# A change to a kernel

A Trainium2 kernel in raw Bass. Each change is traced through the code before it is run; then its result is given, and at the end why.

## The inputs

From the reference program:

~~~python
D_MODEL = 1024
BATCH = 1
SEQ = 256
DEPTH = 1
MIX_WIDTH = D_MODEL
HEAD_DIM = 64
A_WIDTH = D_MODEL // 4
B_WIDTH = D_MODEL // 2
C_WIDTH = D_MODEL // 4
A_HEADS = A_WIDTH // HEAD_DIM
B_HEADS = B_WIDTH // HEAD_DIM
C_GROUPS = C_WIDTH // HEAD_DIM
IN_COLS = 2 * A_WIDTH + 3 * B_WIDTH + 2 * C_WIDTH
CHUNK = 128
MOBA_BLOCK = 256
MOBA_TOPK = 3
Q_BLK = 64
CONV_WIDTH = 31
MEM_LEN = 256
X_HEADS = 4
X_HEAD_DIM = D_MODEL // X_HEADS
D_FF = 4 * D_MODEL
EPS = 1e-6
DEPTH_2 = 2
N_MIXERS = 3
GRID_W = 64
Q_BLOCK = 128
D_FF_2 = 2816
FFN_RES = 0.5
DIFF_HEAD_DIM = 64
DIFF_HEADS = D_MODEL // (2 * DIFF_HEAD_DIM)
ROPE_THETA = 500000.0
ROPE_DIMS = DIFF_HEAD_DIM // 4
NA_HEAD_DIM = 64
NA_HEADS = D_MODEL // NA_HEAD_DIM
NA_WIN_H = 8
NA_WIN_W = 16
GQA_HEAD_DIM = 64
GQA_Q_HEADS = D_MODEL // GQA_HEAD_DIM
GQA_KV_HEADS = GQA_Q_HEADS // 4
AXIAL_THETA = 10000.0
N_A = len(range(0, DEPTH_2, N_MIXERS))
N_B = len(range(1, DEPTH_2, N_MIXERS))
_drawn_inputs = setup_inputs
def setup_inputs(seed=0):
    out = dict(first_inputs(seed))
    for name, value in second_inputs(seed + 1).items():
        if name != "x":
            out[name + "_2"] = value
    return out
def setup_inputs(seed=0):
    import zlib
    import numpy as np
    out = dict(_drawn_inputs(seed))
    spreads = {}
    factors = {'gate_ln_g': 10.465,
     'gate_ln_b': 21.841,
     'b_s': 16.519,
     'conv_gn_b': 12.221,
     'na_rpb_2': 5.675,
     'b_dw': 3.172,
     'conv_gn_g': 2.922,
     'diff_lambda_2': 2.835}
    for name, (base, spread) in spreads.items():
        noise = np.random.default_rng([zlib.crc32(name.encode()), seed]).standard_normal(out[name].shape)
        drawn = base * np.exp(spread * noise) if base else spread * noise
        out[name] = __import__('jax').numpy.asarray(drawn.astype(out[name].dtype))
    for name, factor in factors.items():
        out[name] = (out[name] * factor).astype(out[name].dtype)
    return out
~~~

## The kernel

This version passes the check below. Parts that the changes do not touch are left out, as marked.

~~~python
from contextlib import ExitStack
import numpy as np
import concourse.bass as bass
from concourse import mybir
F32 = mybir.dt.float32
F32R = mybir.dt.float32r
ACT = mybir.ActivationFunctionType
ALU = mybir.AluOpType
AX_X = mybir.AxisListType.X
P = 128
D = 1024
S = 256
KT = D // P
TT = S // P
EPS = 1e-6
NSLOT = 3
CH = 2048
# ... lines 18 to 23 left out
C_RELU = C_CROSS + 8
C_LAYER = C_RELU + 2 * RELU_BLOCKS
PER_LAYER = 2 * 3 * GLU_BLOCKS + 16
N_CHUNKS = C_LAYER + 2 * PER_LAYER
def c_layer(layer):
    c = C_LAYER + layer * PER_LAYER
    return c, c + 3 * GLU_BLOCKS, c + 3 * GLU_BLOCKS + 16
ATT = {
    "moba": dict(units=8, u0=0, e0=0, per_out=2, scale=0.125, parts=1, steps=10),
    "cross": dict(units=4, u0=8, e0=4, per_out=1, scale=1.0 / 16, parts=1, steps=6),
    "diff": dict(units=8, u0=12, e0=8, per_out=1, scale=0.125, parts=2, steps=11),
    "near": dict(units=16, u0=20, e0=16, per_out=2, scale=0.125, parts=1, steps=18),
}
PLAN = {
    "moba": ("g0 a0 K0 glu K1 taps0 K2 taps1 K3 taps2 V0 taps3 V1 conv_mean V2 conv_var V3 conv_out "
             "u0 w0 gate_norm q0 gate_scale k0 v0 mix q1 0 k1 1 v1 mix_out 2 3 o0 4 o3 5 6 o1 7 8 9 o2"),
    "cross": "q0 q1 0 q2 1 q3 2 3 o0 4 o1 5 o2 o3",
    "diff": ("q0 k0 rot0 v0 rot4 lambda q1 0 k1 rot1 1 v1 rot5 q2 2 k2 rot2 3 v2 rot6 q3 4 k3 rot3 5 v3 rot7 "
             "6 o0 7 o1 8 o2 9 10 o3"),
    "near": "q0 k0 v0 q1 0 k1 1 v1 2 q2 3 k2 4 v2 5 6 q3 7 k3 8 v3 9 10 11 o0 12 o1 13 14 o2 15 16 17 o3",
}
STAGES = {"moba": (C_MIX, 0), "cross": (C_CROSS, 18), "diff": (c_layer(0)[1], 22), "near": (c_layer(1)[1], 34)}
def plan(kind):
    c, n = STAGES[kind]
    for word in PLAN[kind].split():
        if len(word) == 2 and word[0].isalpha():
            yield word[0], int(word[1]), c, n
            c += 1
            n += word[0] != "o"
        elif word.isdigit():
            yield "step", int(word), None, None
        else:
            name = word.rstrip("0123456789")
            yield name, int(word[len(name):] or 0), None, None
LAM_INIT = 0.8 - 0.6 * float(np.exp(-0.3 * 0))
def shape_tables():
    t = np.arange(S)
    q = np.arange(P)
    dist = np.zeros((P, TT, S), np.float32)
    for tt in range(TT):
        d = (tt * P + q)[:, None] - t[None, :]
        dist[:, tt] = np.where(d >= 0, d, FAR)
# ... lines 66 to 86 left out
def build(nc, w, table, out):
    with ExitStack() as ctx:
# ... lines 89 to 98 left out
        yT = (sb("yT_hi", [P, KT, S], F32R), sb("yT_lo", [P, KT, S], F32R))
        hid = (sb("hid_hi", [P, 2, S], F32R), sb("hid_lo", [P, 2, S], F32R))
        qT = sb("qT", [P, KT, S])
# ... lines 102 to 106 left out
        uT = big[:, 2 * CH:2 * CH + 512]
# ... lines 108 to 110 left out
        bias = big[:, :].rearrange("p (h j c) -> p h j c", h=16, j=6)
        conv_in = qT[:, 4:7, :].rearrange("p a b -> p (a b)")[:, 0:2 * 286].rearrange("p (i t) -> p i t", i=2)
        b_mix = kT[:, 4:6, :]
# ... lines 114 to 118 left out
        att_bias = sb("att_bias", [P, 2, 512])
        prob = sb("prob", [P, 2, 512])
        probT = sb("probT", [P, 2, 512])
        expd = t1[:, :, :]
        ws_raw = att_bias[:, 0, :].rearrange("p (h t) -> p h t", h=4)
# ... lines 124 to 140 left out
        neg_top = sb("neg_top", [P, 2, 4])
        denom = sb("denom", [P, 2, 4])
        inv_denom = sb("inv_denom", [P, 2, 4])
        ln_s = sb("ln_s", [P, 8])
        hraw = t1[:, 0, 0:512]
        gate = t1[:, 0, 512:1024]
# ... lines 147 to 152 stand in the diff
        ps = ctx.enter_context(nc.psum_tensor("ps", [P, 8, 512], F32))
        landed = [sem(f"chunk_landed_{s}") for s in range(NSLOT)]
        hi_done, lo_done, used = sem("hi_done"), sem("lo_done"), sem("chunk_used")
        gains_in = [sem("gain_post_in"), sem("gain_pre_in")]
        x_in, mem_in, tab_in, small_in = sem("x_in"), sem("mem_in"), sem("tab_in"), sem("small_in")
# ... lines 158 to 162 left out
        b_evac = sem("b_evac")
        gate_done, hraw_done, hid_hi, hid_lo = (sem(n) for n in ("gate_done", "hraw_done", "hid_hi_done", "hid_lo_done"))
        s_ready, m_ready, e_ready, p_ready, t_ready, pt_ready, o_ready, o_hi, o_lo = (
            sem(n) for n in ("scores_ready", "max_ready", "exp_ready", "prob_ready", "probT_turned", "probT_ready",
                             "out_ready", "out_hi", "out_lo"))
        rot_ready, rope_mul, rope_done = sem("rot_ready"), sem("rope_mul"), sem("rope_done")
        sub_sq_done, sub_r, sub_on, sub_turned = (sem(n) for n in ("sub_sq", "sub_r", "sub_on", "sub_turned"))
        v_centered, v_sq, v_r, v_normed, mix_ready, ya_raw, glu_ready, conv_done = (
            sem(n) for n in ("v_centered", "v_sq", "v_r", "v_normed", "mix_ready", "ya_raw", "glu_ready", "conv_done"))
        cm_ready, c_centered, c_sq, c_var, c_root, c_norm, c_silu, yc_hi, yc_lo, ya_hi, ya_lo = (
            sem(n) for n in ("conv_mean", "conv_centered", "conv_sq", "conv_var", "conv_root", "conv_norm",
                             "conv_silu", "yc_hi", "yc_lo", "ya_hi", "ya_lo"))
        lam_dot, lam_exp, lam_ready, bias_masked = sem("lam_dot"), sem("lam_exp"), sem("lam_ready"), sem("bias_masked")
        dve_link, act_link, pool_link = sem("dve_link"), sem("act_link"), sem("pool_link")
        def linker(eng, link_sem):
            count = [0]
            def link(ins):
                count[0] += 1
                ins.then_inc(link_sem, 1)
                eng.wait_ge(link_sem, count[0])
# ... lines 183 to 188 stand in the diff
            return ps[:, 4 + (part if kind == "diff" else u % 2), :]
        PT_BANK, OUT_BANK = 6, 7
        NORM_LAST = [C_CROSS - 1, C_RELU - 1, C_LAYER - 1]
        for layer in range(2):
            f1, c_att, f2 = c_layer(layer)
# ... lines 194 to 204 left out
        def _(sp):
            def load(c, src, dims=KT):
# ... lines 207 to 209 left out
                sp.dma_start(raw[:, slot, :].rearrange("p (k n) -> p k n", k=dims), src).then_inc(landed[slot], 16)
            def load_in_loop(c0, i, per, j, src, dims=KT):
                slot = (c0 + j) % NSLOT
                sp.wait_ge(lo_done, i * per + (c0 + j - NSLOT + 1))
                sp.dma_start(raw[:, slot, :].rearrange("p (k n) -> p k n", k=dims), src).then_inc(landed[slot], 16)
# ... lines 215 to 224 left out
            def load_stage(kind, sources, norm):
                for name, digit, c, _ in plan(kind):
                    if c is None:
                        continue
                    m, at = sources[name]
                    if name == "o":
                        load(c, m[256 * digit:256 * digit + 256, :].rearrange("(k p) n -> p k n", p=P), 2)
                    else:
                        load(c, wcols(m, at + 256 * digit, 256))
                    if name == "q" and kind == "diff":
                        load_bias(32 * digit, 32)
                    if kind == "moba" and c == 2:
                        load_pre_gain(1)
                load_gains(norm)
            def load_bias(p0, n):
                sp.wait_ge(o_lo, ATT["diff"]["e0"])
                rpb = w["na_rpb_2"]
                for p in range(p0, p0 + n):
                    r, c = p // 64, p % 64
                    sp.dma_start(bias[p:p + 1], bass.AP(rpb.tensor, (5 - r) * 31 + 15 - c, [[465, 16], [31, 6], [1, 64]])
# ... lines 245 to 250 left out
            load_stage("moba", dict(g=(w_in, 2304), a=(w_in, 2048), u=(w_in, 0), w=(w_in, 256), q=(w_in, 512),
                                    k=(w_in, 1024), v=(w_in, 1536), K=(w_xkv, 0), V=(w_xkv, D),
                                    o=(w["w_out"][0], 0)), 0)
            load_stage("cross", dict(q=(w["w_xq"][0], 0), o=(w["w_xo"][0], 0)), 1)
# ... lines 255 to 286 left out
        def _(pool):
            link = linker(pool, pool_link)
# ... lines 289 to 303 left out
            ):
                pool.dma_start(dst, src).then_inc(small_in, 16)
# ... lines 306 to 339 left out
            for u in range(8):
                pool.wait_ge(sub_sq_done, TT * (u + 1))
                link(pool.tensor_scalar(sub_stat[:, u % 2, 2:4], sub_stat[:, u % 2, 0:2], EPS, None, ALU.add))
# ... lines 343 to 346 left out
            for h in range(16):
                pool.tensor_tensor(bias[:, h], bias[:, h],
                                   window.rearrange("p (j c) -> p j c", j=1).broadcast_to([P, 6, 64]),
                                   ALU.add).then_inc(bias_masked, 1)
# ... lines 351 to 353 left out
        def _(act):
            link = linker(act, act_link)
            def split(c):
                if c >= N_CHUNKS:
                    return
                slot = c % NSLOT
                act.wait_ge(landed[slot], 16 * (c // NSLOT + 1))
                if c >= NSLOT:
                    act.wait_ge(used, c - NSLOT + 1)
                act.copy(w_hi[:, slot, :], raw[:, slot, :]).then_inc(hi_done, 1)
            def split_in_loop(c, i, per):
                if isinstance(i, int):
                    return split(c + i * per)
# ... lines 367 to 369 left out
                act.copy(w_hi[:, slot, :], raw[:, slot, :]).then_inc(hi_done, 1)
            def squares(n, src, src_ready):
                for t in range(TT):
# ... lines 373 to 378 left out
                    act.activation(dump, src[:, t, :], ACT.Square, scale=1.0 / 32,
                                   accum_out=ssq[:, k:k + 1]).then_inc(sq_pre, 1)
            def turned_hi(n, dst, bank=4):
                for b in range(4):
                    t, k0 = b // 2, 4 * (b % 2)
                    act.wait_ge(turned, 4 * n + b + 1)
                    act.copy(dst[0][:, k0:k0 + 4, t * P:(t + 1) * P],
                             ps[:, bank + b, :].rearrange("p (k s) -> p k s", k=4)).then_inc(h_hi, 1)
            def norm(j):
                for t in range(TT):
# ... lines 389 to 393 left out
                    act.activation(t1[:, t, :], ps[:, 2 * t:2 * t + 2, :].rearrange("p a b -> p (a b)"), ACT.Square,
                                   scale=1.0 / 32, accum_out=ssq[:, k:k + 1]).then_inc(sq_post, 1)
                if j < N_NORMS - 1:
                    squares(2 + j, x, lambda t: act.wait_ge(x_new, TT * j + t + 1))
                    turned_hi(2 + j, hT)
            def attention_step(kind, s):
                a = ATT[kind]
                n_units, u0, per, parts = a["units"], a["u0"], a["per_out"], a["parts"]
                if kind == "diff" and s >= 3:
# ... lines 403 to 408 stand in the diff
                    if u >= 2:
                        act.wait_ge(o_ready, u0 + u - 1)
                    act.copy(probT[:, u % 2, :], ps[:, PT_BANK, :]).then_inc(pt_ready, 1)
                if kind != "diff" and s >= 2 and (s - 2) % per == per - 1:
                    u = s - 2
                    act.wait_ge(o_ready, u0 + u + 1)
                    if kind == "cross":
                        act.copy(yT[0][:, 2 * u:2 * u + 2, :],
                                 ps[:, OUT_BANK, :].rearrange("p (a s) -> p a s", a=2)).then_inc(o_hi, 1)
# ... lines 418 to 437 stand in the diff
                    if u >= 2:
                        act.wait_ge(sub_on, u - 1)
                    for t in range(TT):
                        if u or t:
                            act.wait_ge(sub_sq_done, TT * u + t)
                        act.activation(sub_dump[:, 0, 0:P], ps[:, OUT_BANK, t * P:(t + 1) * P], ACT.Square,
                                       scale=P ** -0.5, accum_out=sub_stat[:, u % 2, t:t + 1]
                                       ).then_inc(sub_sq_done, 1)
            def other_step(name):
# ... lines 447 to 449 left out
                if name == "conv_out":
                    act.wait_ge(c_var, 1)
                    act.wait_ge(const_set, 2)
                    act.activation(glu_a, ps[:, 3, :], ACT.Sqrt, bias=eps_col[:, 0:1]).then_inc(c_root, 1)
                    act.wait_ge(c_norm, 1)
                    for i in range(2):
                        act.activation(glu_a[:, 256 * i:256 * i + 256], sig[:, 256 * i:256 * i + 256], ACT.Silu,
                                       scale=par[:, 64 + i:65 + i], bias=par[:, 66 + i:67 + i]).then_inc(c_silu, 1)
                    act.wait_ge(c_silu, 2)
                    act.copy(yT[0][:, 6:8, :], glu_a.rearrange("p (a s) -> p a s", a=2)).then_inc(yc_hi, 1)
                if name == "gate_norm":
                    for t in range(TT):
                        act.wait_ge(v_centered, t + 1)
                        act.activation(prob[:, t, 0:256], va[:, t, :], ACT.Square, scale=1.0 / 16,
# ... lines 464 to 470 stand in the diff
            def product_out(kind, name, digit, n):
                bank = b_bank(n)
                tiles = slice(2 * digit, 2 * digit + 2)
                if name == "g":
                    ins = act.activation(sig, bank, ACT.Sigmoid)
                elif name == "a":
                    ins = act.copy(glu_a, bank)
                elif name == "u":
                    ins = act.activation(uT, bank, ACT.Gelu)
                elif name == "w":
                    link(act.activation(va[:, 0, :], bank[:, 0:256], ACT.Gelu, accum_out=ln_s[:, 0:1]))
                    ins = act.activation(va[:, 1, :], bank[:, 256:512], ACT.Gelu, accum_out=ln_s[:, 1:2])
                elif name in "vV":
                    dst = vv if name == "v" else vm
                    ins = act.copy(dst[:, :, 256 * digit:256 * digit + 256], bank.rearrange("p (t d) -> p t d", t=TT))
                else:
                    dst = {"q": qT, "k": kT, "K": kmT}[name]
# ... lines 488 to 503 stand in the diff
            squares(1, mem_rows, lambda t: act.wait_ge(mem_in, 16))
            turned_hi(0, hT)
            turned_hi(1, yT, 0)
            stage("moba")
            norm(0)
            stage("cross")
# ... lines 510 to 512 left out
            split(C_RELU + NSLOT)
            act.wait_ge(hraw_done, 1)
            act.copy(hid[0][:, :, :], hraw.rearrange("p (a s) -> p a s", a=2)).then_inc(hid_hi, 1)
            with act.Fori(0, (RELU_BLOCKS - 1) // 3) as i:
                for j in range(3):
# ... lines 518 to 524 left out
                    act.copy(hid[0][:, :, :], hraw.rearrange("p (a s) -> p a s", a=2)).then_inc(hid_hi, 1)
                    split_in_loop(c0 + NSLOT + 2 * j + 1, i, 6)
            split(C_LAYER - 1 + NSLOT)
            norm(2)
            def gated(c0, f):
# ... lines 530 to 532 left out
                split(c0 + NSLOT)
                split(c0 + 1 + NSLOT)
                act.wait_ge(hraw_done, b0 + 1)
                act.copy(hid[0][:, :, :], hraw.rearrange("p (a s) -> p a s", a=2)).then_inc(hid_hi, 1)
                def step(i):
# ... lines 538 to 545 left out
                    act.copy(hid[0][:, :, :], hraw.rearrange("p (a s) -> p a s", a=2)).then_inc(hid_hi, 1)
                    split_in_loop(c + NSLOT + 2, i, 3)
                with act.Fori(0, GLU_BLOCKS - 2) as i:
                    step(i)
                step(GLU_BLOCKS - 2)
                split(c0 + 3 * GLU_BLOCKS - 1 + NSLOT)
            for layer, kind in enumerate(("diff", "near")):
# ... lines 553 to 560 left out
        def _(dve):
            link = linker(dve, dve_link)
            def split(c):
                if c >= N_CHUNKS:
                    return
                slot = c % NSLOT
                dve.wait_ge(hi_done, c + 1)
                dve.tensor_tensor(w_lo[:, slot, :], raw[:, slot, :], w_hi[:, slot, :],
                                  ALU.subtract).then_inc(lo_done, 1)
# ... lines 570 to 576 left out
            def scale_rows(n, src, dst):
                for t in range(TT):
# ... lines 579 to 582 left out
                    dve.scalar_tensor_tensor(dst[:, t, :], src[:, t, :], rstd[:, k:k + 1], gain[:, 1, :],
                                             ALU.mult, ALU.mult).then_inc(normed, 1)
# ... lines 585 to 591 left out
            def norm(j):
                for t in range(TT):
# ... lines 594 to 597 left out
                    dve.scalar_tensor_tensor(t1[:, t, :], ps[:, 2 * t:2 * t + 2, :].rearrange("p a b -> p (a b)"),
                                             rstd[:, k:k + 1], gain[:, 0, :], ALU.mult, ALU.mult).then_inc(t1_post, 1)
                    dve.wait_ge(t1_post, TT * j + t + 1)
                    dve.scalar_tensor_tensor(x[:, t, :], t1[:, t, :], half.get(j, 1.0), x[:, t, :],
                                             ALU.mult, ALU.add).then_inc(x_new, 1)
# ... lines 603 to 605 left out
            for c in range(NSLOT):
                split(c)
# ... lines 608 to 612 left out
            dve.tensor_scalar(sub_gain[:, :], sub_gain[:, :], 1.0 - LAM_INIT, None, ALU.mult)
# ... lines 614 to 616 left out
            turned_lo(1, yT, 0)
            def conv_taps(k0, k1):
                for k in range(k0, k1):
                    for i in range(2):
                        acc = sig[:, 256 * i:256 * i + 256]
                        tap = par[:, 2 * k + i:2 * k + i + 1]
                        if k == 0:
                            dve.tensor_scalar(acc, conv_in[:, i, 0:S], tap, par[:, 62 + i:63 + i],
                                              ALU.mult, ALU.add).then_inc(conv_done, 1)
                        else:
                            dve.wait_ge(conv_done, 2 * (k - 1) + i + 1)
                            dve.scalar_tensor_tensor(acc, conv_in[:, i, k:k + S], tap, acc,
                                                     ALU.mult, ALU.add).then_inc(conv_done, 1)
            def other_step(name, digit):
                if name == "glu":
                    dve.wait_ge(b_evac, 2)
                    dve.wait_ge(const_set, 3)
                    dve.tensor_tensor(conv_in[:, :, 30:30 + S], glu_a.rearrange("p (i s) -> p i s", i=2),
                                      sig.rearrange("p (i s) -> p i s", i=2), ALU.mult).then_inc(glu_ready, 1)
                    dve.wait_ge(glu_ready, 1)
                    dve.wait_ge(par_ready, 2)
                if name == "taps":
                    conv_taps(8 * digit, min(8 * digit + 8, 31))
# ... lines 640 to 642 left out
                if name == "conv_out":
                    dve.wait_ge(c_root, 1)
                    link(dve.reciprocal(glu_a, glu_a))
                    dve.tensor_tensor(sig, sig, glu_a, ALU.mult).then_inc(c_norm, 1)
                    dve.wait_ge(yc_hi, 1)
                    dve.tensor_tensor(yT[1][:, 6:8, :], glu_a.rearrange("p (a s) -> p a s", a=2), yT[0][:, 6:8, :],
                                      ALU.subtract).then_inc(yc_lo, 1)
                if name == "gate_norm":
                    dve.wait_ge(b_evac, 12)
                    link(dve.tensor_scalar(ln_s[:, 2:4], ln_s[:, 0:2], 1.0 / 256, None, ALU.mult))
# ... lines 653 to 655 left out
                if name == "gate_scale":
                    for t in range(TT):
                        dve.wait_ge(v_r, t + 1)
                        link(dve.scalar_tensor_tensor(va[:, t, :], va[:, t, :], ln_s[:, 6 + t:7 + t], ln_g,
                                                      ALU.mult, ALU.mult))
# ... lines 661 to 670 stand in the diff
                    for j in range(2):
                        dve.tensor_tensor_reduce(sub_out[:, j, 0:64], lam_rows[:, 2 * j, :],
                                                 lam_rows[:, 2 * j + 1, :], 1.0, 0.0, ALU.mult, ALU.add,
                                                 lam[:, j:j + 1]).then_inc(lam_dot, 1)
                    dve.wait_ge(lam_exp, 1)
                    link(dve.tensor_tensor(lam[:, 5:6], lam[:, 3:4], lam[:, 2:3], ALU.subtract))
# ... lines 677 to 683 stand in the diff
                def scores_max(s):
                    b = s % 2
                    dve.wait_ge(s_ready, u0 + s + 1)
                    if s >= 2:
                        dve.wait_ge(e_ready, u0 + s - 1)
                    if kind == "moba":
                        slope = 2.0 ** -(s + 1)
                        link(dve.scalar_tensor_tensor(att_bias[:, b, :], dist, -slope / a["scale"],
                                                      score_bank(kind, s, 0),
                                                      ALU.mult, ALU.add))
                        src = att_bias[:, b, :].rearrange("p (j s) -> p j s", j=n)
                    elif kind == "near":
                        if s == 0:
                            dve.wait_ge(bias_masked, 16)
                        for t in range(TT):
                            ins = dve.scalar_tensor_tensor(
                                att_bias[:, b, 256 * t:256 * t + 256].rearrange("p (j c) -> p j c", j=4),
                                score_bank(kind, s, 0)[:, 256 * t:256 * t + 256].rearrange("p (j c) -> p j c", j=4),
                                a["scale"],
                                bias[:, s, 2 - 2 * t:6 - 2 * t, :], ALU.mult, ALU.add)
                        link(ins)
                        src = att_bias[:, b, :].rearrange("p (j s) -> p j s", j=n)
                    elif parts == 2:
                        src = ps[:, 4:6, :].rearrange("p a (j s) -> p (a j) s", j=2)
                    else:
                        src = score_bank(kind, s, 0).rearrange("p (j s) -> p j s", j=n)
                    link(dve.tensor_reduce(top[:, b, 0:n], src, AX_X, ALU.max))
                    dve.tensor_scalar(neg_top[:, b, 0:n], top[:, b, 0:n],
                                      -1.0 if kind == "near" else -a["scale"], None, ALU.mult).then_inc(m_ready, 1)
                def normalise(u):
                    b = u % 2
                    dve.wait_ge(e_ready, u0 + u + 1)
                    link(dve.reciprocal(inv_denom[:, b, 0:n], denom[:, b, 0:n]))
                    if u >= 2:
                        dve.wait_ge(t_ready, u0 + u - 1)
                    if parts == 2:
                        link(dve.tensor_scalar(inv_denom[:, b, 2:4], inv_denom[:, b, 2:4], lam[:, 4:5], None, ALU.mult))
                    for t in range(TT):
                        ins = dve.tensor_scalar(prob[:, b, 256 * t:256 * t + 256], expd[:, b, 256 * t:256 * t + 256],
                                                inv_denom[:, b, t:t + 1], None, ALU.mult)
                    if parts == 2:
                        link(ins)
                        for t in range(TT):
                            dst = prob[:, b, 256 * t:256 * t + 256]
                            ins = dve.scalar_tensor_tensor(dst, expd[:, b, 512 + 256 * t:768 + 256 * t],
                                                           inv_denom[:, b, 2 + t:3 + t], dst, ALU.mult, ALU.add)
                    ins.then_inc(p_ready, 1)
                def sub_norm(u):
                    dve.wait_ge(sub_r, u + 1)
                    if u >= 2:
                        dve.wait_ge(sub_turned, u - 1)
                    for t in range(TT):
                        ins = dve.scalar_tensor_tensor(sub_out[:, u % 2, t * P:(t + 1) * P],
                                                       ps[:, OUT_BANK, t * P:(t + 1) * P],
                                                       sub_stat[:, u % 2, 2 + t:3 + t], sub_gain[:, :],
                                                       ALU.mult, ALU.mult)
                    ins.then_inc(sub_on, 1)
                def out_lo(u):
                    if u % per != per - 1:
                        return
                    e = u // per
                    dve.wait_ge(o_hi, a["e0"] + e + 1)
                    bank = ps[:, OUT_BANK, :]
                    if kind == "diff":
                        tiles, src = slice(u, u + 1), bank[:, 256:512].rearrange("p (a s) -> p a s", a=1)
                    elif kind == "cross":
                        tiles, src = slice(2 * u, 2 * u + 2), bank.rearrange("p (a s) -> p a s", a=2)
                    else:
# ... lines 752 to 771 stand in the diff
                dve.wait_ge(hid_hi, n)
                dve.tensor_tensor(hid[1][:, :, :], hraw.rearrange("p (a s) -> p a s", a=2), hid[0][:, :, :],
                                  ALU.subtract).then_inc(hid_lo, 1)
            def rope(j):
                order = [d for name, d, _, _ in plan("diff") if name == "rot"].index(j)
                dst = (qT, kT)[j // 4][:, 2 * (j % 4):2 * (j % 4) + 2, :]
                sin2, cos2 = (m.rearrange("p (a s) -> p a s", a=1).broadcast_to([P, 2, S]) for m in (sin, cos))
                part = rope_t.rearrange("p (a s) -> p a s", a=2)
# ... lines 780 to 782 left out
                dve.tensor_tensor(part, ps[:, 2 + order % 2, :].rearrange("p (a s) -> p a s", a=2), sin2,
                                  ALU.mult).then_inc(rope_mul, 1)
                link(dve.tensor_tensor(dst, dst, cos2, ALU.mult))
                dve.wait_ge(rope_mul, order + 1)
                dve.tensor_tensor(dst, dst, part, ALU.add).then_inc(rope_done, 1)
            stage("moba")
            norm(0)
            stage("cross")
            norm(1)
            dve.wait_ge(gate_done, 1)
            dve.scalar_tensor_tensor(hraw, ps[:, 4, :], 0.0, gate, ALU.max, ALU.mult).then_inc(hraw_done, 1)
            split(C_RELU + NSLOT)
            hidden_lo(1)
            with dve.Fori(0, (RELU_BLOCKS - 1) // 3) as i:
                for j in range(3):
# ... lines 798 to 800 left out
                    dve.scalar_tensor_tensor(hraw, ps[:, 4, :], 0.0, gate,
                                             ALU.max, ALU.mult).then_inc(hraw_done, 1)
# ... lines 803 to 805 left out
            split(C_LAYER - 1 + NSLOT)
            norm(2)
            def gated(c0, f):
                b0 = g0 = RELU_BLOCKS + GLU_BLOCKS * f
                split(c0 + NSLOT)
                dve.wait_ge(gate_done, g0 + 1)
                dve.wait_ge(used, c0 + 2)
                dve.tensor_tensor(hraw, gate, ps[:, 5, :], ALU.mult).then_inc(hraw_done, 1)
                split(c0 + 1 + NSLOT)
                hidden_lo(b0 + 1)
                def step(i):
# ... lines 817 to 821 left out
                    dve.tensor_tensor(hraw, gate, ps[:, 5, :], ALU.mult).then_inc(hraw_done, 1)
# ... lines 823 to 825 left out
                with dve.Fori(0, GLU_BLOCKS - 2) as i:
                    step(i)
                step(GLU_BLOCKS - 2)
                split(c0 + 3 * GLU_BLOCKS - 1 + NSLOT)
            for layer, kind in enumerate(("diff", "near")):
# ... lines 831 to 838 left out
        def _(pe):
# ... lines 840 to 849 left out
            def rows_product(src, tiles, slot, width, banks, first, last, half_sem=None):
                wh, wl = (m[:, slot, :].rearrange("p (k n) -> p k n", k=len(tiles)) for m in (w_hi, w_lo))
                for t in range(TT):
# ... lines 853 to 860 left out
                    if t == 0 and half_sem is not None:
                        ins.then_inc(half_sem, 1)
                return ins
            def turn(n, src=t1, bank=4):
                for t in range(TT):
                    pe.wait_ge(normed, TT * n + t + 1)
                    for b in range(2):
                        for k in range(4):
                            col = P * (4 * b + k)
                            ins = pe.transpose(ps[:, bank + 2 * t + b, k * P:(k + 1) * P], src[:, t, col:col + P],
                                               ident)
                        ins.then_inc(turned, 1)
            def attention_step(kind, s):
                a = ATT[kind]
                n_units, u0, per, parts = a["units"], a["u0"], a["per_out"], a["parts"]
                def scores(s):
                    if s >= (1 if parts == 2 else 2):
                        pe.wait_ge(e_ready, u0 + s - (0 if parts == 2 else 1))
                    for part in range(parts):
                        for t in range(TT):
                            o = score_bank(kind, s, part)[:, 256 * t:256 * t + 256]
                            if kind == "cross":
# ... lines 883 to 885 left out
                            else:
                                head = 2 * s + part if parts == 2 else s
                                rows = slice(64 * (head % 2), 64 * (head % 2) + 64)
                                ins = pe.matmul(o, qT[rows, head // 2, t * P:(t + 1) * P], kT[rows, head // 2, :],
                                                start=True, stop=True)
                    ins.then_inc(s_ready, 1)
                def turn_prob(u):
                    b = u % 2
                    pe.wait_ge(p_ready, u0 + u + 1)
                    if u >= 1:
                        pe.wait_ge(pt_ready, u0 + u)
                    for kt in range(TT):
                        for t in range(TT):
                            ins = pe.transpose(ps[:, PT_BANK, 256 * kt + t * P:256 * kt + (t + 1) * P],
                                               prob[:, b, 256 * t + kt * P:256 * t + (kt + 1) * P], ident)
                    ins.then_inc(t_ready, 1)
                def weigh_values(u):
                    b, e = u % 2, u // per
                    pe.wait_ge(pt_ready, u0 + u + 1)
                    bank = ps[:, OUT_BANK, :]
                    if kind == "diff":
                        if u:
                            pe.wait_ge(o_lo, a["e0"] + u)
                        for t in range(TT):
                            for kt in range(TT):
                                col = 256 * kt + t * P
                                ins = pe.matmul(bank[:, t * P:(t + 1) * P], probT[:, b, col:col + P],
                                                vv[:, kt, P * u:P * u + P], start=(kt == 0), stop=(kt == TT - 1))
                        ins.then_inc(o_ready, 1)
                        return
                    if e:
                        pe.wait_ge(o_lo, a["e0"] + e)
                    values = vm if kind == "cross" else vv
                    for et in range(2 if kind == "cross" else 1):
                        if kind == "cross":
                            o, cols = bank[:, 256 * et:256 * et + 256], slice(256 * u + P * et, 256 * u + P * et + P)
                        else:
                            o, cols = bank[64 * (u % 2):64 * (u % 2) + 64, 0:256], slice(64 * u, 64 * u + 64)
                        for kt in range(TT):
                            ins = pe.matmul(o, values[:, kt, cols], probT[:, b, 256 * kt:256 * kt + 256],
                                            start=(kt == 0), stop=(kt == TT - 1))
                    ins.then_inc(o_ready, 1)
                def turn_result(u):
                    pe.wait_ge(sub_on, u + 1)
                    for t in range(TT):
                        ins = pe.transpose(ps[:, OUT_BANK, 256 + t * P:256 + (t + 1) * P],
                                           sub_out[:, u % 2, t * P:(t + 1) * P], ident)
# ... lines 933 to 948 stand in the diff
                    pe.wait_ge(conv_done, 62)
                    pe.matmul(ps[:, 2, :], group_mean, sig, start=True, stop=True).then_inc(cm_ready, 1)
                if name == "conv_var":
                    pe.wait_ge(c_sq, 1)
                    pe.matmul(ps[:, 3, :], group_mean, glu_a, start=True, stop=True).then_inc(c_var, 1)
# ... lines 954 to 962 left out
                if name == "rot":
                    order = [d for n, d, _, _ in plan("diff") if n == "rot"].index(digit)
                    chunk_n = [n for name, d, _, n in plan("diff") if name == "qk"[digit // 4] and d == digit % 4][0]
                    pe.wait_ge(b_evac, chunk_n + 1)
                    if order >= 2:
                        pe.wait_ge(rope_mul, order - 1)
                    for n in range(2):
                        ins = pe.matmul(ps[:, 2 + order % 2, 256 * n:256 * n + 256], rot,
                                        (qT, kT)[digit // 4][:, 2 * (digit % 4) + n, :], start=True, stop=True)
                    ins.then_inc(rot_ready, 1)
            def stage(kind):
                outs = 0
                n_last = 0
                for name, digit, c, n in plan(kind):
                    if name == "step":
                        if digit < ATT[kind]["units"] or digit == 2:
                            pe.wait_ge(b_evac, n_last)
                        attention_step(kind, digit)
                        continue
                    if c is None:
                        other_step(kind, name, digit, n_last)
                        continue
                    pe.wait_ge(lo_done, c + 1)
                    if name == "o":
                        out_product(kind, digit, c, outs, n_last)
                        outs += 1
                        continue
                    if n >= 2:
                        pe.wait_ge(b_evac, n - 1)
                    src = yT if name in "KV" else hT
                    if name in "wvV":
                        ins = rows_product(src, range(KT), c % NSLOT, 256,
                                           [[b_bank(n)[:, 256 * t:256 * t + 256]] for t in range(TT)], True, True)
                    else:
                        ins = transposed_product(src, c % NSLOT, b_bank(n))
                    ins.then_inc(used, 1)
                    n_last = n
            def out_product(kind, digit, c, outs, n_last):
                if outs == 0:
                    pe.wait_ge(b_evac, n_last + 1)
                    if kind == "moba":
                        pe.wait_ge(c_root, 1)
                        pe.wait_ge(ya_lo, 1)
                    if kind == "diff":
                        pe.wait_ge(rope_mul, 8)
                if kind == "moba" and digit in (0, 3):
                    if digit == 3:
                        pe.wait_ge(yc_lo, 1)
                elif kind == "moba":
                    pe.wait_ge(o_lo, 2 * digit)
                elif kind == "cross":
                    pe.wait_ge(o_lo, ATT[kind]["e0"] + digit + 1)
                else:
                    pe.wait_ge(o_lo, ATT[kind]["e0"] + 2 * digit + 2)
                banks = [[ps[:, 2 * t + nb, :] for nb in range(2)] for t in range(TT)]
                rows_product(yT, range(2 * digit, 2 * digit + 2), c % NSLOT, 512, banks, outs == 0, outs == 3,
# ... lines 1019 to 1029 left out
            stage("moba")
            turn(2)
            pe.wait_ge(h_lo, 12)
            stage("cross")
# ... lines 1034 to 1057 left out
            def gated(c0, f):
                b0 = g0 = RELU_BLOCKS + GLU_BLOCKS * f
                def step(i, opens):
# ... lines 1061 to 1102 left out
~~~

## The check

Each version is built for the chip and then run in the instruction-level simulator with its race detector on. The run must end, and the outputs must be finite and agree with the reference within bounds. A version can fail by a data race, a semaphore race, a deadlock, NaN or inf, wrong values, a read of memory that it has not written, or a refusal by the build. The simulator fills memory that was never written with NaN and refuses most reads of bytes that still belong to an earlier tile.

## Change 1, to the kernel above

~~~diff
--- before.py
+++ after.py
@@ -147,6 +147,7 @@
         rope_t = sb("rope_t", [P, 512])
         sub_dump = att_bias
         sub_out = sb("sub_out", [P, 2, S])
+        gated_u = sub_out[:, :, :].rearrange("p a s -> p (a s)")
         sub_stat = sb("sub_stat", [P, 2, 4])
         eps_col = sb("eps_col", [P, 1])
         mem_rows = big[:, 2 * CH:3 * CH].rearrange("p (t d) -> p t d", t=TT)
@@ -183,6 +184,10 @@
             return link
         def row_bcast(ap, n):
             return bass.AP(ap.tensor, ap.offset, [[0, P], [1, n]])
+        def items(kind):
+            todo = list(plan(kind))
+            for i, item in enumerate(todo):
+                yield item, i + 1 < len(todo) and todo[i + 1][0] == "step"
         def b_bank(n):
             return ps[:, n % 2, :]
         def score_bank(kind, u, part):
@@ -403,6 +408,20 @@
                     u = s - 3
                     act.wait_ge(sub_turned, u + 1)
                     act.copy(yT[0][:, u, :], ps[:, OUT_BANK, 256:512]).then_inc(o_hi, 1)
+                if s < n_units:
+                    b = s % 2
+                    act.wait_ge(m_ready, u0 + s + 1)
+                    if s >= 2:
+                        act.wait_ge(p_ready, u0 + s - 1)
+                    for j in range(2 * parts):
+                        if kind in ("moba", "near"):
+                            src = att_bias[:, b, 256 * j:256 * j + 256]
+                        else:
+                            src = score_bank(kind, s, j // 2)[:, 256 * (j % 2):256 * (j % 2) + 256]
+                        ins = act.activation(expd[:, b, 256 * j:256 * j + 256], src, ACT.Exp,
+                                             bias=neg_top[:, b, j:j + 1], scale=1.0 if kind == "near" else a["scale"],
+                                             accum_out=denom[:, b, j:j + 1])
+                    ins.then_inc(e_ready, 1)
                 if 0 <= s - 1 < n_units:
                     u = s - 1
                     act.wait_ge(t_ready, u0 + u + 1)
@@ -418,20 +437,6 @@
                     else:
                         act.copy(yT[0][:, (2 if kind == "moba" else 0) + u // 2, :],
                                  ps[:, OUT_BANK, 0:256]).then_inc(o_hi, 1)
-                if s < n_units:
-                    b = s % 2
-                    act.wait_ge(m_ready, u0 + s + 1)
-                    if s >= 2:
-                        act.wait_ge(p_ready, u0 + s - 1)
-                    for j in range(2 * parts):
-                        if kind in ("moba", "near"):
-                            src = att_bias[:, b, 256 * j:256 * j + 256]
-                        else:
-                            src = score_bank(kind, s, j // 2)[:, 256 * (j % 2):256 * (j % 2) + 256]
-                        ins = act.activation(expd[:, b, 256 * j:256 * j + 256], src, ACT.Exp,
-                                             bias=neg_top[:, b, j:j + 1], scale=1.0 if kind == "near" else a["scale"],
-                                             accum_out=denom[:, b, j:j + 1])
-                    ins.then_inc(e_ready, 1)
                 if kind == "diff" and 0 <= s - 2 < n_units:
                     u = s - 2
                     act.wait_ge(o_ready, u0 + u + 1)
@@ -464,7 +469,7 @@
                                        accum_out=ln_s[:, 4 + t:5 + t]).then_inc(v_sq, 1)
                 if name == "mix_out":
                     act.wait_ge(ya_raw, 1)
-                    act.copy(yT[0][:, 0:2, :], prob[:, 0, :].rearrange("p (a s) -> p a s", a=2)).then_inc(ya_hi, 1)
+                    act.copy(yT[0][:, 0:2, :], gated_u.rearrange("p (a s) -> p a s", a=2)).then_inc(ya_hi, 1)
                 if name == "lambda":
                     act.wait_ge(lam_dot, 2)
                     act.activation(lam[:, 2:4], lam[:, 0:2], ACT.Exp).then_inc(lam_exp, 1)
@@ -488,16 +493,23 @@
                     ins = act.copy(dst[:, tiles, :], bank.rearrange("p (a s) -> p a s", a=2))
                 ins.then_inc(b_evac, 1)
             def stage(kind):
-                for name, digit, c, n in plan(kind):
+                late = None
+                for (name, digit, c, n), step_next in items(kind):
                     if name == "step":
                         attention_step(kind, digit)
+                        if late is not None:
+                            split(late)
+                        late = None
                     elif c is None:
                         other_step(name)
                     else:
                         if name != "o":
                             act.wait_ge(used, c + 1)
                             product_out(kind, name, digit, n)
-                        split(c + NSLOT)
+                        if step_next:
+                            late = c + NSLOT
+                        else:
+                            split(c + NSLOT)
             for c in range(NSLOT):
                 split(c)
             squares(0, x, lambda t: act.wait_ge(x_in, 16))
@@ -661,10 +673,10 @@
                         dve.tensor_tensor(va[:, t, :], va[:, t, :], ln_b, ALU.add).then_inc(v_normed, 1)
                 if name == "mix_out":
                     dve.wait_ge(mix_ready, 1)
-                    link(dve.tensor_tensor(prob[:, 1, :], ps[:, 2, :], b_mix.rearrange("p a s -> p (a s)"), ALU.add))
-                    dve.tensor_tensor(prob[:, 0, :], prob[:, 1, :], uT, ALU.mult).then_inc(ya_raw, 1)
+                    link(dve.tensor_tensor(rope_t[:, :], ps[:, 2, :], b_mix.rearrange("p a s -> p (a s)"), ALU.add))
+                    dve.tensor_tensor(gated_u, rope_t[:, :], uT, ALU.mult).then_inc(ya_raw, 1)
                     dve.wait_ge(ya_hi, 1)
-                    dve.tensor_tensor(yT[1][:, 0:2, :], prob[:, 0, :].rearrange("p (a s) -> p a s", a=2),
+                    dve.tensor_tensor(yT[1][:, 0:2, :], gated_u.rearrange("p (a s) -> p a s", a=2),
                                       yT[0][:, 0:2, :], ALU.subtract).then_inc(ya_lo, 1)
                     dve.wait_ge(ya_lo, 1)
                 if name == "lambda":
@@ -677,7 +689,7 @@
                     link(dve.tensor_scalar(lam[:, 4:5], lam[:, 5:6], LAM_INIT, None, ALU.subtract))
                 if name == "rot":
                     rope(digit)
-            def attention_step(kind, s):
+            def attention_step(kind, s, done_before, chunk_next):
                 a = ATT[kind]
                 n_units, u0, per, parts = a["units"], a["u0"], a["per_out"], a["parts"]
                 n = 2 * parts
@@ -752,20 +764,31 @@
                         tile = (2 if kind == "moba" else 0) + e
                         tiles, src = slice(tile, tile + 1), bank[:, 0:256].rearrange("p (a s) -> p a s", a=1)
                     dve.tensor_tensor(yT[1][:, tiles, :], src, yT[0][:, tiles, :], ALU.subtract).then_inc(o_lo, 1)
-                if kind == "diff" and s >= 3:
-                    sub_norm(s - 3)
-                if 0 <= s - 1 < n_units:
-                    normalise(s - 1)
                 if s < n_units:
                     scores_max(s)
-                if s >= (3 if kind == "diff" else 2):
-                    out_lo(s - (3 if kind == "diff" else 2))
+                if kind == "diff" and s >= 3:
+                    out_lo(s - 3)
+                if 0 <= s - 1 < n_units and not done_before:
+                    normalise(s - 1)
+                if s < n_units and chunk_next:
+                    normalise(s)
+                if kind == "diff" and 0 <= s - 2 < n_units:
+                    sub_norm(s - 2)
+                if kind != "diff" and s >= 2:
+                    out_lo(s - 2)
             def stage(kind):
-                for name, digit, c, n in plan(kind):
+                late, done_before = None, False
+                for (name, digit, c, n), step_next in items(kind):
                     if name == "step":
-                        attention_step(kind, digit)
+                        attention_step(kind, digit, done_before, not step_next)
+                        done_before = not step_next
+                        if late is not None:
+                            split(late)
+                        late = None
                     elif c is None:
                         other_step(name, digit)
+                    elif step_next:
+                        late = c + NSLOT
                     else:
                         split(c + NSLOT)
             def hidden_lo(n):
@@ -933,16 +956,14 @@
                     ins.then_inc(sub_turned, 1)
                 if kind == "diff" and s >= 3:
                     turn_result(s - 3)
-                if 0 <= s - 1 < n_units:
-                    turn_prob(s - 1)
-                if kind != "diff" and s >= 2:
-                    weigh_values(s - 2)
                 if s < n_units:
                     if kind == "diff":
                         order = [d for name, d, _, _ in plan("diff") if name == "rot"]
                         pe.wait_ge(rope_done, 1 + max(order.index(s // 2), order.index(4 + s // 2)))
                     scores(s)
-                if kind == "diff" and 0 <= s - 2 < n_units:
+                if 0 <= s - 1 < n_units:
+                    turn_prob(s - 1)
+                if 0 <= s - 2 < n_units:
                     weigh_values(s - 2)
             def other_step(kind, name, digit, n_done):
                 if name == "conv_mean":
~~~

### Trace

1. The hunks in order.
 - Allocation: `gated_u` is a flat [P,512] view of `sub_out`.
 - `items(kind)` pairs each plan item with "the next item is a step".
 - ACT `attention_step`: the exp block (`m_ready`, `p_ready`, `expd`, `denom`, `e_ready`) moves ahead of the probT copy and the yT copies.
 - ACT `mix_out` reads `gated_u` instead of `prob[:, 0, :]`.
 - ACT `stage`: `split(c + NSLOT)` is deferred past a directly following step.
 - DVE `mix_out`: scratch is `rope_t` and `gated_u`.
 - DVE `attention_step`: new order, `normalise(s)` may run in its own step, and `sub_norm` runs at s-2.
 - DVE `stage`: the same deferral of splits, plus `done_before`.
 - PE: order becomes turn_result, scores, turn_prob, weigh_values.

2. Is `gated_u` legal and free? `sub_out` is [P, 2, 256] F32, so the flat view is 512 columns, matching `prob[:, 0, :]`, and no space is added. The printed users of `sub_out` are lambda, sub_norm and turn_result, all in diff. `rope_t` is [P, 512], and its printed user is `rope`, also diff. No printed moba line touches either.

3. Ordering in `mix_out`. DVE writes `rope_t` under `link`, which waits for completion. It then writes `gated_u` with `ya_raw`, and ACT waits `ya_raw` 1. ACT copies to `yT[0]` with `ya_hi`, DVE waits `ya_hi` 1 and reads both, then waits `ya_lo` 1. Later, lambda writes `sub_out` on DVE, after both readers have been observed. The link is needed, because the Trainium skill's VectorE page says a same-engine read-after-write is not safe without a semaphore. It is present.

4. Why the scratch had to move: plan moba has `q1 0 k1 1 v1 mix_out 2 3`. Step 1 is followed by v1, so `normalise(1)` now fills `prob[:, 1]` before `mix_out`, while PE reads it at step 2. With the old scratch this would be overwritten. With `rope_t` and `gated_u` no `prob` byte is touched by `mix_out`. The old `gate_norm` dump into `prob` precedes `v_sq`. Step 0 on PE is issued after gate_norm, mix and q1, and `normalise(0)` waits `e_ready` 1, so that dump comes earlier too. The question closes.

5. Is each unit normalised exactly once? Moba: step 0 has `chunk_next` true, giving normalise(0). Step 1 has `done_before` true, skips 0 and does 1. Step 2 skips 1, and the next item is step 3, so 2 is not done. Step 3 has `done_before` False: normalise(2), then normalise(3) since o0 follows. Step 4 skips 3 and does 4, step 5 skips 4 and does not do 5, and step 6 does 5 then 6. Step 7 skips 6 and leaves 7, and step 8 does 7. The `0 <= s - 1 < n_units` guard stops unit 8 in step 9. Diff: step 7 is followed by o1, so 7 is done there and step 8 skips it. `p_ready` counts stay in unit order.

6. Can an early `normalise(s)` wait for ever? It waits `e_ready` u0+s+1, from ACT's exp(s), now near the top of ACT step s. That needs `m_ready` (scores_max(s), first on DVE) and `p_ready` for unit s-2, already done by step s-1. Its other wait, `t_ready` u0+s-1, is turn_prob(s-2) in PE step s-1. PE scores(s) needs `e_ready` of s-2, or of s-1 in diff, from earlier ACT steps. No cycle.

7. Non-diff middle trip, s=5 of moba. PE: scores(5) into bank 5 after exp(3); turn_prob(4) waits `p_ready` 5, given in DVE step 4; weigh_values(3) waits `pt_ready` 4 (ACT step 4) and, with e=1, `o_lo` 1 (out_lo of unit 1, DVE step 3). ACT: exp(5), probT copy of 4 after `t_ready` 5 and `o_ready` 3, then the yT copy after `o_ready` 4. DVE: scores_max(5), then out_lo(3) after `o_hi` 2. All sources sit earlier or parallel without a loop. Cross: weigh_values(u) wants out_lo(u-1) from DVE step u+1, and runs in PE step u+2, so that holds.

8. Diff, s=5. PE turn_result(2) waits `sub_on` 3, from sub_norm(2) in DVE step 4, which hangs on Pool's `sub_r` 3 and ACT's squares in ACT step 4, fed by weigh_values(2) in PE step 4. ACT step 5 opens with `sub_turned` 3, then `o_hi`. DVE does scores_max(5), out_lo(2), the due normalise, then sub_norm(3). PE weigh_values(3) waits `o_lo` e0+3, which is out_lo(2) in DVE step 5. out_lo(2) precedes normalise and sub_norm, so nothing loops. Had out_lo stayed last behind sub_norm(3), that would have been a cycle; the new order avoids it. Last trips: step 9 does weigh_values(7) and sub_norm(7), step 10 does turn_result(7) and out_lo(7), and o3 waits e0+8.

9. Bank 7 in diff: squares(u) on ACT come before sub_norm(u) through `sub_r`; turn_result(u) follows `sub_on`; the ACT copy follows `sub_turned`; out_lo follows `o_hi`; weigh_values(u+1) follows `o_lo`. The six accesses form one chain, so the collision that the Trainium skill's PSUM page warns of for one bank and quadrant cannot occur. `sub_out[:, u % 2]` is protected by `sub_turned` u-1, from PE step u+1, before DVE step u+2 needs it. `sub_stat` on ACT waits `sub_on` u-1.

10. Score banks with scores issued earlier: in diff, banks 4 and 5 are rewritten only after `e_ready` of s-1, and exp followed scores_max's read. In cross, bank 4+s%2 waits for exp(s-2). In moba and near, exp reads `att_bias`, after DVE's bank read. scores(1) into bank 5 no longer follows turn_prob(0). Bank 5's earlier readers are the turned copies, covered for cross by `pe.wait_ge(h_lo, 12)`; the matching lines of the later stages are left out, but hT is needed by every product before step 0.

11. Same-engine hazards from the new DVE order. `inv_denom[:, b]` is overwritten by reciprocal(u) after `e_ready` for u, and exp(u) waited `p_ready` for u-2, so its readers are complete. `denom[:, b]` and `expd[:, b]` rest on the same `p_ready` wait. `neg_top[:, b]` and `att_bias[:, b]` rest on `e_ready` s-1. probT on ACT rests on `o_ready` u0+u-1.

12. Deferred splits. On both engines a split moves past exactly one step, and `late` is flushed before any later chunk, so split order and the `hi_done`/`lo_done` counts stay. PE needs `lo_done` c+4 only at chunk c+3, after that step on PE. For moba k1 the split belongs to o3 and comes after step 1. SP's next load waits on `lo_done`, and no step waits on that load; bias loads wait `o_lo` 8, from cross. Every plan ends with an `o` chunk and no step after it, so no `late` is lost.

13. Operands of earlier scores and products: scores(s) stays in PE step s behind `pe.wait_ge(b_evac, n_last)` and, in diff, behind `rope_done`. Step 2 of diff wants rot1 and rot5, both placed before it. lambda precedes step 0, so `normalise(0)` in step 0 reads a written `lam[:, 4:5]`. Output products: cross o2 waits e0+3, out_lo(2) in step 4, before it; near o3 waits e0+8, unit 15 in step 17.

14. Weighing: the riskiest new access is `normalise(1)` writing `prob[:, 1]` before `mix_out`, closed by the move to `dve.tensor_tensor(gated_u, rope_t[:, :], uT, ALU.mult)`. Next is the diff order, closed by out_lo(s-3) ahead of sub_norm(s-2). No fault was found; what remains is hidden lines that might use `rope_t` or `sub_out` in moba. The forecast is a pass.

Verdict before the run: it passes the check (chance of passing: 90 in 100).

### Result

The version failed with a data race.

~~~text
RaceCondition: Single-core race (core 0)
READ(qT) without proper synchronization with prior op WRITE(qT) which is Activation instruction #112, but this READ is only synchronized with Activation instructions through #110.
Prior Instruction I-1051 : ACT TensorCopy wait:S[chunk_used]>=26 out=[dt.float32@qT_set+1536:[[2048, 128], [1, 512]]] in=[dt.float32@ps_set+512:[[4096, 128], [1, 512]]]  update:S[b_evac]++1
Current Instruction I-4789 :  PE Matmult wait:S[exp_ready]>=10 out=[dt.float32@ps_set+2560:[[4096, 128], [1, 256]]] in=[dt.float32@big_set+1536:[[6144, 128], [1, 256]], dt.float32@qT_set+1536:[[2048, 128], [1, 128]]] start_tensor_calc=True stop_tensor_calc=False tile_size=(128, 128) tile_position=(0, 0) 
~~~

## Trying a fix

The message names two ends. ACT #112 evacuates a product at `chunk_used` 26, c = 25, so cross q3 (n = 21), into `qT` tiles 6 and 7. The PE matmul waits `exp_ready` 10 = 8 + 3 - 1, so it is cross `scores(3)`, reading tile 6. At step 3 `pe.wait_ge(b_evac, n_last)` waits for 21, which covers evacuations through n = 20; q3's is the 22nd. exp(1) precedes it on ACT. Formerly `turn_prob(2)` stood first, and its `p_ready` followed exp(2), behind q3's evacuation. Moving `scores(s)` ahead removed that cover. The wait must count n_last + 1 when the last unit is scored. Moba and near read chunks already counted; diff has `rope_done`. Mending the count keeps the new order and leaves steps 0 to 2 unblocked.

~~~diff
--- before.py
+++ after.py
@@ -998,5 +998,5 @@
                     if name == "step":
                         if digit < ATT[kind]["units"] or digit == 2:
-                            pe.wait_ge(b_evac, n_last)
+                            pe.wait_ge(b_evac, n_last + (digit == ATT[kind]["units"] - 1))
                         attention_step(kind, digit)
                         continue
~~~

Cross step 3 now waits for `b_evac` 22, which q3's evacuation gives before ACT step 2; that evacuation needs only PE's q3 product and ACT step 1, so no cycle forms. In the other stages the last unit follows the first output product, which already waited for n_last + 1. No space is added. What remains is a second fault hidden by the first, perhaps through left-out lines, but the other score operands recount cleanly. Chance of passing: 90 in 100.

The patched version passed the check.

The run confirms that waiting for 22 removes the race; the patched version was not run on a chip. It is a cure: elsewhere the raised count was already waited for before the first output product, so no overlap and no part of the change is given up. No other place needs mending. "needs only PE's q3 product and ACT step 1" omits the deferred `split(27)` between step 1 and the copy; it makes no cycle.

## Why change 1 failed

The deciding rule is the code's counting: product n raises `b_evac` to n + 1, so a wait for n proves only the products before n. The Trainium skill's overview gives the other half: engines synchronise only through semaphores, and unsynchronised access to the same memory is a real hazard. A chip could therefore read stale qT (not run). Before the change, `turn_prob(2)` and `weigh_values(1)` ran first, and their waits follow q3's copy.

The trace in hindsight. Step 13 went wrong. It closed the moved scores with "scores(s) stays in PE step s behind `pe.wait_ge(b_evac, n_last)`", assuming that this wait covers the operands. It never set `n_last` against the +1 of `ins.then_inc(b_evac, 1)`, nor counted cross.

Printed values were enough: cross starts at n = 18, so q0 to q3 are 18 to 21. Steps 0, 1 and 2 wait for 19, 20 and 21 and need exactly q0, q1 and q2. No chunk stands between steps 2 and 3, so the count stays while the need grows by one.

Step 10 treated the move as a question of score banks. For cross it recorded the wait on exp(s-2), but never asked which `qT` writes that exp follows. Step 7 traced a moba middle trip and, for cross, only the `o_lo` wait. Step 14 was then wrong that only hidden lines remained: the wait that did not cover the read stood in printed lines.

To carry over. When a block is moved ahead of others on one engine, list the waits of the blocks it now precedes. Then check, with the real counts of every stage, that its remaining waits cover each operand, minding whether a semaphore value of n includes item n.
